# Second-layer attention: softmax normalisation, the interleaving of query projection, attention pairs and output-weight preparation, and one small pad tile

A Trainium2 kernel in Tile, reviewed for correctness before it was run.

## The reference

~~~python
import math
import jax, jax.numpy as jnp
from jax import lax
import numpy as np
D_MODEL = 1024
BATCH = 1
SEQ = 256
DEPTH = 2
N_A_LAYERS = (DEPTH + 1) // 2
N_B_LAYERS = DEPTH - N_A_LAYERS
HEAD_DIM = 64
MEM_HEADS = 4
MEM_WIDTH = MEM_HEADS * HEAD_DIM
PRIMARY_WIDTH = D_MODEL - MEM_WIDTH
B_HEADS = PRIMARY_WIDTH // HEAD_DIM
CONV_CH = PRIMARY_WIDTH
CONV_WIDTH = 31
D_FF = 256 * ((8 * D_MODEL // 3 + 255) // 256)
MOBA_BLOCK = 256
MOBA_TOPK = 3
Q_CHUNK = 16
ROPE_THETA = 500000.0
ROPE_DIM = HEAD_DIM // 4
EPS = 1e-6
kernel_name = 'conformer_conv_moba_yoco_hybrid'
def rms_norm(x, g):
    xf = x.astype(jnp.float32)
    y = xf * lax.rsqrt(jnp.mean(xf * xf, axis=-1, keepdims=True) + EPS)
    return (y * g.astype(jnp.float32)).astype(x.dtype)
def layer_norm(x, g, b):
    xf = x.astype(jnp.float32)
    xc = xf - jnp.mean(xf, axis=-1, keepdims=True)
    y = xc * lax.rsqrt(jnp.mean(xc * xc, axis=-1, keepdims=True) + EPS)
    return (y * g.astype(jnp.float32) + b.astype(jnp.float32)).astype(x.dtype)
def swiglu(x, w_gate, w_up, w_down):
    return (jax.nn.silu(x @ w_gate) * (x @ w_up)) @ w_down
def partial_rope(x, positions):
    half = ROPE_DIM // 2
    inv_freq = 1.0 / (ROPE_THETA ** (jnp.arange(0, ROPE_DIM, 2, dtype=jnp.float32) / ROPE_DIM))
    ang = positions.astype(jnp.float32)[..., None] * inv_freq
    cos = jnp.cos(ang)[:, :, None, :]
    sin = jnp.sin(ang)[:, :, None, :]
    xr = x[..., :ROPE_DIM].astype(jnp.float32)
    x1, x2 = xr[..., :half], xr[..., half:]
    rot = jnp.concatenate([x1 * cos - x2 * sin, x2 * cos + x1 * sin], axis=-1)
    return jnp.concatenate([rot.astype(x.dtype), x[..., ROPE_DIM:]], axis=-1)
def conformer_conv(u, dw_kernel, dw_bias, ln_g, ln_b):
    a, gate = jnp.split(u, 2, axis=-1)
    h = a * jax.nn.sigmoid(gate)
    h = lax.conv_general_dilated(h, dw_kernel.astype(h.dtype), window_strides=(1,),
                                 padding=[(CONV_WIDTH - 1, 0)],
                                 dimension_numbers=('NWC', 'WIO', 'NWC'),
                                 feature_group_count=CONV_CH) + dw_bias
    return jax.nn.silu(layer_norm(h, ln_g, ln_b))
def memory_attention(q, mem_n, w_mem_kv, q_g, k_g):
    B, S = q.shape[:2]
    M = mem_n.shape[1]
    k, v = jnp.split(mem_n @ w_mem_kv, 2, axis=-1)
    k = rms_norm(k.reshape(B, M, MEM_HEADS, HEAD_DIM), k_g)
    v = v.reshape(B, M, MEM_HEADS, HEAD_DIM)
    q = rms_norm(q.reshape(B, S, MEM_HEADS, HEAD_DIM), q_g)
    logits = jnp.einsum('bshd,bmhd->bhsm', q, k).astype(jnp.float32) * (HEAD_DIM ** -0.5)
    p = jax.nn.softmax(logits, axis=-1).astype(v.dtype)
    return jnp.einsum('bhsm,bmhd->bshd', p, v).reshape(B, S, MEM_WIDTH)
def shared_moba_kv(h, positions, kv_norm_g, w_kv, k_norm_g):
    B, S, _ = h.shape
    k, v = jnp.split(rms_norm(h, kv_norm_g) @ w_kv, 2, axis=-1)
    k = partial_rope(rms_norm(k.reshape(B, S, B_HEADS, HEAD_DIM), k_norm_g), positions)
    v = v.reshape(B, S, B_HEADS, HEAD_DIM)
    n_blocks = -(-S // MOBA_BLOCK)
    pad = n_blocks * MOBA_BLOCK - S
    def to_blocks(t):
        t = jnp.pad(t, ((0, 0), (0, pad), (0, 0), (0, 0)))
        return t.reshape(B, n_blocks, MOBA_BLOCK, B_HEADS, HEAD_DIM).transpose(0, 3, 1, 2, 4)
    k_blocks = to_blocks(k)
    v_blocks = to_blocks(v)
    k_mean = jnp.mean(k_blocks.astype(jnp.float32), axis=3).astype(k_blocks.dtype)
    return k_blocks, v_blocks, k_mean
def moba_attention(q, k_blocks, v_blocks, k_mean):
    B, S, H, Dh = q.shape
    n_blocks = k_blocks.shape[2]
    topk = min(MOBA_TOPK, n_blocks)
    n_chunks = S // Q_CHUNK
    scale = Dh ** -0.5
    q_chunks = q.reshape(B, n_chunks, Q_CHUNK, H, Dh).transpose(1, 0, 3, 2, 4)
    b_idx = jnp.arange(B)[:, None, None, None]
    h_idx = jnp.arange(H)[None, :, None, None]
    def chunk_attend(args):
        q_c, c = args
        start = c * Q_CHUNK
        own = start // MOBA_BLOCK
        gate = jnp.einsum('bhqd,bhnd->bhqn', q_c, k_mean).astype(jnp.float32)
        gate = jnp.where(jnp.arange(n_blocks) < own, gate, -jnp.inf)
        _, sel = lax.top_k(gate, topk)
        valid = jnp.arange(topk) < own
        k_sel = k_blocks[b_idx, h_idx, sel]
        v_sel = v_blocks[b_idx, h_idx, sel]
        k_own = lax.dynamic_index_in_dim(k_blocks, own, axis=2, keepdims=False)
        v_own = lax.dynamic_index_in_dim(v_blocks, own, axis=2, keepdims=False)
        s_sel = jnp.einsum('bhqd,bhqnjd->bhqnj', q_c, k_sel).astype(jnp.float32) * scale
        s_sel = jnp.where(valid[:, None], s_sel, -jnp.inf)
        s_own = jnp.einsum('bhqd,bhjd->bhqj', q_c, k_own).astype(jnp.float32) * scale
        q_pos = start + jnp.arange(Q_CHUNK)
        k_pos = own * MOBA_BLOCK + jnp.arange(MOBA_BLOCK)
        s_own = jnp.where(k_pos[None, :] <= q_pos[:, None], s_own, -jnp.inf)
        logits = jnp.concatenate([s_sel.reshape(B, H, Q_CHUNK, topk * MOBA_BLOCK), s_own], axis=-1)
        p = jax.nn.softmax(logits, axis=-1).astype(v_blocks.dtype)
        p_sel = p[..., :topk * MOBA_BLOCK].reshape(B, H, Q_CHUNK, topk, MOBA_BLOCK)
        p_own = p[..., topk * MOBA_BLOCK:]
        return (jnp.einsum('bhqnj,bhqnjd->bhqd', p_sel, v_sel)
                + jnp.einsum('bhqj,bhjd->bhqd', p_own, v_own))
    out = lax.map(chunk_attend, (q_chunks, jnp.arange(n_chunks)))
    return out.transpose(1, 0, 3, 2, 4).reshape(B, S, H * Dh)
def setup_inputs(seed: int = 0) -> dict:
    key = jax.random.key(seed)
    it = iter(jax.random.split(key, 64))
    def w(shape, fan_in):
        return jax.random.normal(next(it), shape, jnp.float32) * fan_in ** -0.5
    def gain(shape):
        return 1.0 + 0.01 * jax.random.normal(next(it), shape, jnp.float32)
    def bias(shape):
        return 0.01 * jax.random.normal(next(it), shape, jnp.float32)
    x = jax.random.normal(next(it), (BATCH, SEQ, D_MODEL), jnp.float32)
    mem = jax.random.normal(next(it), (BATCH, 256, D_MODEL), jnp.float32)
    offsets = jax.random.randint(next(it), (BATCH, 1), 0, 8192, dtype=jnp.int32)
    positions = (offsets + jnp.arange(SEQ, dtype=jnp.int32)[None, :]).astype(jnp.int32)
    return {
        'x': x, 'mem': mem, 'positions': positions,
        'ffn1_norm_g': gain((DEPTH, D_MODEL)),
        'ffn1_w_gate': w((DEPTH, D_MODEL, D_FF), D_MODEL),
        'ffn1_w_up': w((DEPTH, D_MODEL, D_FF), D_MODEL),
        'ffn1_w_down': w((DEPTH, D_FF, D_MODEL), D_FF),
        'mix_norm_g': gain((DEPTH, D_MODEL)),
        'mem_norm_g': gain((DEPTH, D_MODEL)),
        'w_mem_kv': w((DEPTH, D_MODEL, 2 * MEM_WIDTH), D_MODEL),
        'mem_q_norm_g': gain((DEPTH, HEAD_DIM)),
        'mem_k_norm_g': gain((DEPTH, HEAD_DIM)),
        'w_o': w((DEPTH, PRIMARY_WIDTH + MEM_WIDTH, D_MODEL), PRIMARY_WIDTH + MEM_WIDTH),
        'ffn2_norm_g': gain((DEPTH, D_MODEL)),
        'ffn2_w_gate': w((DEPTH, D_MODEL, D_FF), D_MODEL),
        'ffn2_w_up': w((DEPTH, D_MODEL, D_FF), D_MODEL),
        'ffn2_w_down': w((DEPTH, D_FF, D_MODEL), D_FF),
        'a_w_in': w((N_A_LAYERS, D_MODEL, 2 * CONV_CH + MEM_WIDTH), D_MODEL),
        'a_dw_kernel': w((N_A_LAYERS, CONV_WIDTH, 1, CONV_CH), CONV_WIDTH),
        'a_dw_bias': bias((N_A_LAYERS, CONV_CH)),
        'a_ln_g': gain((N_A_LAYERS, CONV_CH)),
        'a_ln_b': bias((N_A_LAYERS, CONV_CH)),
        'kv_norm_g': gain((D_MODEL,)),
        'w_kv': w((D_MODEL, 2 * PRIMARY_WIDTH), D_MODEL),
        'k_norm_g': gain((HEAD_DIM,)),
        'b_w_in': w((N_B_LAYERS, D_MODEL, PRIMARY_WIDTH + MEM_WIDTH), D_MODEL),
        'b_q_norm_g': gain((N_B_LAYERS, HEAD_DIM)),
    }
def reference(x, mem, positions, ffn1_norm_g, ffn1_w_gate, ffn1_w_up, ffn1_w_down,
              mix_norm_g, mem_norm_g, w_mem_kv, mem_q_norm_g, mem_k_norm_g, w_o,
              ffn2_norm_g, ffn2_w_gate, ffn2_w_up, ffn2_w_down,
              a_w_in, a_dw_kernel, a_dw_bias, a_ln_g, a_ln_b,
              kv_norm_g, w_kv, k_norm_g, b_w_in, b_q_norm_g):
    B, S, _ = x.shape
    h = x
    shared_kv = None
    for layer in range(DEPTH):
        if layer == N_A_LAYERS:
            shared_kv = shared_moba_kv(h, positions, kv_norm_g, w_kv, k_norm_g)
        h = h + 0.5 * swiglu(rms_norm(h, ffn1_norm_g[layer]), ffn1_w_gate[layer],
                             ffn1_w_up[layer], ffn1_w_down[layer])
        hn = rms_norm(h, mix_norm_g[layer])
        if layer < N_A_LAYERS:
            u = hn @ a_w_in[layer]
            primary = conformer_conv(u[..., :2 * CONV_CH], a_dw_kernel[layer], a_dw_bias[layer],
                                     a_ln_g[layer], a_ln_b[layer])
            q_mem = u[..., 2 * CONV_CH:]
        else:
            j = layer - N_A_LAYERS
            u = hn @ b_w_in[j]
            q = rms_norm(u[..., :PRIMARY_WIDTH].reshape(B, S, B_HEADS, HEAD_DIM), b_q_norm_g[j])
            k_blocks, v_blocks, k_mean = shared_kv
            primary = moba_attention(partial_rope(q, positions), k_blocks, v_blocks, k_mean)
            q_mem = u[..., PRIMARY_WIDTH:]
        mem_out = memory_attention(q_mem, rms_norm(mem, mem_norm_g[layer]), w_mem_kv[layer],
                                   mem_q_norm_g[layer], mem_k_norm_g[layer])
        h = h + jnp.concatenate([primary, mem_out], axis=-1) @ w_o[layer]
        h = h + 0.5 * swiglu(rms_norm(h, ffn2_norm_g[layer]), ffn2_w_gate[layer],
                             ffn2_w_up[layer], ffn2_w_down[layer])
    return h
_drawn_inputs = setup_inputs
def setup_inputs(seed=0):
    import zlib
    import numpy as np
    out = dict(_drawn_inputs(seed))
    spreads = {}
    factors = {'ffn1_norm_g': 8.0,
     'mix_norm_g': 8.0,
     'mem_norm_g': 8.0,
     'mem_q_norm_g': 8.0,
     'mem_k_norm_g': 8.0,
     'ffn2_norm_g': 8.0,
     'a_dw_bias': 35.936,
     'a_ln_g': 64.0,
     'a_ln_b': 64.0,
     'kv_norm_g': 34.272,
     'k_norm_g': 35.813,
     'b_q_norm_g': 38.359}
    for name, (base, spread) in spreads.items():
        noise = np.random.default_rng([zlib.crc32(name.encode()), seed]).standard_normal(out[name].shape)
        drawn = base * np.exp(spread * noise) if base else spread * noise
        out[name] = __import__('jax').numpy.asarray(drawn.astype(out[name].dtype))
    for name, factor in factors.items():
        out[name] = (out[name] * factor).astype(out[name].dtype)
    return out
~~~

## The kernel before

This version passed the check below.

Parts that the change does not touch are left out, as marked.

~~~python
from contextlib import ExitStack
import numpy as np
import concourse.bass as bass
import concourse.tile as tile
from concourse import mybir
from concourse._compat import with_exitstack
F32 = mybir.dt.float32
F32R = mybir.dt.float32r
BF16 = mybir.dt.bfloat16
I32 = mybir.dt.int32
AF = mybir.ActivationFunctionType
ALU = mybir.AluOpType
AX = mybir.AxisListType
P = 128
DM = 1024
KD = DM // P
SEQ = 256
NT = SEQ // P
DFF = 2816
KF = DFF // P
HD = 64
MEM_HEADS = 4
MW = MEM_HEADS * HD
PW = DM - MW
BH = PW // HD
NPAIR = BH // 2
CC = PW // P
TAPS = 31
PAD = TAPS - 1
ROT = 16
HALF = ROT // 2
EPS = 1e-6
SCALE = HD ** -0.5
CH = 2048
HC = 1024
NB = 2 * MW
WARM = 12
MASKED = 1e30
SPLIT_CHUNKS = 2
DVE_TAPS = (14, 31, 0, 31, 18)
POOL_TAPS = (17, 0, 31, 0, 13)
HALF_CH = P // 2
SHIFTS = (TAPS + 1) // 2
PADH = PAD // 2
MEM_AT = 9
FIRST_CAT = 3
TURN_AT = 3
MADE_AT = (4, 6, 8)
BEHIND = 4
SLACK = 64
HOMES = {"ahs": 64, "bhs": 64, "chs": 64, "dhs": 64, "my0": 192, "by0": 192, "ay0": 128, "cat0": 128, "cat1": 128}
Q_AT = 6
CNR_AT = 4
INV_FREQ = [float.fromhex(h) for h in (
    "0x1.0000000000000p+0", "0x1.8d27600000000p-3", "0x1.3411900000000p-5", "0x1.ddee9e0000000p-8",
    "0x1.72ba420000000p-10", "0x1.1f91f00000000p-12", "0x1.be21880000000p-15", "0x1.5a0f4e0000000p-17")]
TWO_PI = 6.283185307179586
PI_1 = 6.28125
PI_2 = 0.0019340515136718750
PI_3 = TWO_PI - PI_1 - PI_2
ROUND = 12582912.0
V_FFN1, V_MIX, V_MEM, V_FFN2, V_KV = 0, 16, 32, 48, 64
V_TAP = 72
V_CB = V_TAP + CC * TAPS
V_LG = V_CB + CC
V_LB = V_LG + CC
V_PP = V_LB + CC
V_PB = V_PP + 4 * SHIFTS
NV = V_PB + 2
G_MQ, G_MK, G_K, G_Q = 0, 2, 4, 5
NG = 6
C_ID, C_MASK, C_FREQ = 0, P, 3 * P
NCONST = 3 * P + HALF
@with_exitstack
def tile_kernel(ctx: ExitStack, tc: tile.TileContext, w, xT, memT, pos, vec, hg, const, out):
    nc = tc.nc
    yp = ctx.enter_context(tc.tile_pool(name="yp", bufs=2))
    cp = ctx.enter_context(tc.tile_pool(name="cp", bufs=1))
    wp = ctx.enter_context(tc.tile_pool(name="wp", bufs=3))
    tp = ctx.enter_context(tc.tile_pool(name="tp", bufs=2))
    op = ctx.enter_context(tc.tile_pool(name="op", bufs=4))
    hp_ = ctx.enter_context(tc.tile_pool(name="hp", bufs=1))
    ps = ctx.enter_context(tc.tile_pool(name="ps", bufs=2, space=bass.MemoryType.PSUM))
    cst = cp.tile([P, NCONST], F32, name="cst")
    vt = cp.tile([P, NV], F32, name="vt")
    gt = cp.tile([P, NG * HD], F32, name="gt")
    pt = cp.tile([P, NT], I32, name="pt")
    x = cp.tile([P, KD, SEQ], F32, name="x")
    mT = cp.tile([P, KD, SEQ], F32, name="mT", tag="t8k")
    ident = cst[:, C_ID:C_ID + P]
    busy = cp.tile([P, 512], BF16, name="busy")
    nc.vector.memset(busy, 1.0)
    pw = ps.tile([P, 512], F32, name="pw", tag="sc", bufs=2)
    for i in range(WARM):
        nc.tensor.matmul(pw, busy[:, :P], busy, start=True, stop=True)
    onec = cp.tile([P, 1], F32, name="onec")
    nc.vector.memset(onec, 1.0 / DM)
    warm = cp.tile([P, 1], F32, name="warm")
    nc.scalar.dma_start(vt[:, :V_TAP], vec[:, :V_TAP])
    raw0 = wp.tile([P, CH], F32, name="raw0", tag="raw", bufs=3)
    q = HC // 2
    for tiles, cols in ((slice(0, 1), slice(0, q)), (slice(1, 2), slice(q, HC)), (slice(2, 4), slice(HC, CH)),
                        (slice(4, KD), None)):
        nc.sync.dma_start(x[:, tiles], xT[:, tiles])
        if cols is not None:
            nc.sync.dma_start(raw0[:, cols], w[0][:, cols])
    nc.scalar.activation(warm, onec, AF.Silu)
    onel = cp.tile([P, 1], F32, name="onel")
    nc.vector.memset(onel, 1.0 / PW)
    onem = cp.tile([P, P], F32, name="onem")
    nc.vector.memset(onem, 1.0 / PW)
    mhalf = cp.tile([P, 16], F32, name="mhalf")
    nc.vector.memset(mhalf, -0.5)
    state = {"flip": False, "chunk": 0, "half": 0, "raw": None, "order": "", "last": {}}
    def behind(i, other):
        tc.add_manual_dep(i.ins, other.ins.name,
                          mybir.DependencyInfo(mybir.DependencyClass.NoSync, mybir.DependencyReason.DATA),
                          reason="issue order")
    def in_order(engine, i):
        last = state["last"].get(engine)
        if engine in state["order"] and last is not None:
            behind(i, last)
        state["last"][engine] = i
        return i
    def tables(func):
        behind(nc.scalar.activation(warm, onec, func), state["func"])
    def mmul(*a, **k):
        return in_order("P", nc.tensor.matmul(*a, **k))
    def transp(*a, **k):
        in_order("P", nc.tensor.transpose(*a, **k))
    def load_chunk(n):
        if n == 0:
            return raw0
        raw = wp.tile([P, CH], F32, name=f"raw{n}", tag="raw", bufs=3)
# ... lines 135 to 144 left out
    def half_hi():
# ... lines 146 to 149 left out
        wh = op.tile([P, HC], F32R, name=f"wh{n}_{h}", tag="wh", bufs=4)
        wl = op.tile([P, HC], F32R, name=f"wl{n}_{h}", tag="wl", bufs=4)
        state["chunk"], state["half"] = (n, 1) if h == 0 else (n + 1, 0)
        q = HC // 2 if n < 2 else HC
        parts = [slice(c, c + q) for c in range(0, HC, q)]
        def hi(s):
            state["act"] = nc.scalar.activation(wh[:, s], raw[:, s], AF.Copy)
            return state["act"]
        def lo(s):
            state["dve"] = nc.vector.tensor_tensor(wl[:, s], raw[:, s], wh[:, s].bitcast(F32), op=ALU.subtract)
            return state["dve"]
        return wh, wl, parts, hi, lo
    def half_chunk():
        wh, wl, parts, hi, lo = half_hi()
        for s in parts:
            hi(s)
            lo(s)
        return wh, wl
    def tiles_of(n_half):
        for n in range(n_half):
            wh, wl = half_chunk()
            for i in range(8):
                yield wh[:, i * P:(i + 1) * P], wl[:, i * P:(i + 1) * P]
    def mm3(o, wt, y, k, first, last, **kw):
        h, l = wt
# ... lines 175 to 178 left out
    def mm_run(jobs, y, low_first=False):
        passes = []
        for o, wt, k in jobs:
            passes.append((o, wt[0], y[:, k].rearrange("p a s -> p (a s)")))
        for o, wt, k in jobs:
            passes.append((o[:, :SEQ], wt[1], y[:, k, 0]))
        return passes[len(jobs):] + passes[:len(jobs)] if low_first else passes
    def mm_passes(passes, first=True, last=True):
        for i, (o, w_, y_) in enumerate(passes):
            mmul(o, w_, y_, start=first and i == 0, stop=last and i == len(passes) - 1, skip_group_check=True)
    def next_turn():
        state["flip"] = not state["flip"]
        return not state["flip"]
    def mm_group(o, y):
        for k, wt in enumerate(tiles_of(1)):
            mm3(o[:, :SEQ], wt, y, k, k == 0, k == KD - 1)
    def mm_group2(o, y):
        mm_passes(mm_run([(o, wt, k) for k, wt in enumerate(tiles_of(1))], y, next_turn()))
    def both_halves(name, o, tag):
        c = tp.tile([P, SEQ], F32, name=name + "c", tag="cvq")
        nc.scalar.activation(c, o[:, SEQ:], AF.Copy)
        a = tp.tile([P, SEQ], F32, name=name, tag=tag)
        nc.vector.tensor_tensor(a, o[:, :SEQ], c, op=ALU.add)
        return a
    def mm3_tok(o, wh, wl, y, t, k, c, first, last, **kw):
        s = slice(t * P, (t + 1) * P)
        i = mmul(o, y[:, k, 0, s], wh[:, c], start=first, stop=False, **kw)
        mmul(o, y[:, k, 0, s], wl[:, c], start=False, stop=False, **kw)
        mmul(o, y[:, k, 1, s], wh[:, c], start=False, stop=last, **kw)
        return i
    def psum(name, tag="mm", bufs=4):
        return ps.tile([P, 512], F32, name=name, tag=tag, bufs=bufs)
# ... lines 211 to 213 left out
    def y_tiles(name):
        return at_home(yp.tile([P, KD * 2 * SEQ + SLACK], F32R, name=name, tag="y"), name)
    def y_both(name):
        whole = at_home(yp.tile([P, KD * 2 * SEQ + SLACK], F32, name=name + "w", tag="y"), name)
# ... lines 218 to 236 left out
    def square_sum(name, acc, src, first, adder=nc.gpsimd):
        if first:
            nc.scalar.activation(acc, src, AF.Square)
        else:
            sq = tp.tile([P, SEQ], F32, name=name, tag="sq")
            nc.scalar.activation(sq, src, AF.Square)
            adder.tensor_tensor(acc, acc, sq, op=ALU.add)
    def mean_cols(name, acc):
# ... lines 245 to 247 left out
        v = tp.tile([P, NT], F32, name=name + "v", tag="rv")
# ... lines 249 to 251 left out
    def rstd_cols(name, acc):
        v = mean_cols(name, acc)
        r = tp.tile([P, NT], F32, name=name, tag="rc", bufs=3)
        nc.gpsimd.tensor_tensor(r, v, mhalf[:, :NT], op=ALU.pow)
        return r
    def query_eps(name, v):
        e = cp.tile([P, NT], F32, name=name, tag="qe")
        nc.vector.tensor_scalar(e, v, HD * EPS, None, op0=ALU.mult)
        return e
    def bcast_rows(name, r):
# ... lines 262 to 265 left out
        rb = tp.tile([P, SEQ], F32, name=name, tag="rb")
# ... lines 267 to 271 left out
    def new_acc(name):
        return tp.tile([P, SEQ], F32, name=name, tag="acc")
    def ffn(name, y, acc, nexts, store=False, both=False, hook=None, after=None, hook_down=None, rb=None):
        hs = at_home(hp_.tile([P, KF * 2 * SEQ + SLACK], F32R, name=name + "hs", tag="hs"), name + "hs")
        first = acc is None
        for j in range(KF):
# ... lines 278 to 281 left out
            if first and j == 0:
# ... lines 283 to 292 left out
                sq = cp.tile([P, KD, SEQ], F32, name="sq0", tag="kv")
# ... lines 294 to 322 left out
            s = tp.tile([P, SEQ], F32, name=f"{name}s{j}", tag="s")
# ... lines 324 to 333 left out
        for m in range(KD):
# ... lines 335 to 351 left out
            else:
                d = tp.tile([P, SEQ], F32, name=f"{name}d{m}", tag="g")
# ... lines 354 to 366 left out
    def heads_norm(name, t, n):
        sq = tp.tile([P, MW], F32, name=name + "q", tag="sq")
        nc.scalar.activation(sq[:, :n * HD], t, AF.Square)
        ms = tp.tile([P, 4], F32, name=name + "m", tag="ms")
        nc.vector.tensor_reduce(ms[:, :n], sq[:, :n * HD].rearrange("p (h d) -> p h d", d=HD), axis=AX.X, op=ALU.add)
        return ms
    def rope(name, q3, t):
        n = q3.shape[1]
        a = tp.tile([P, 4, ROT], F32, name=name + "a", tag="ra")
        b = tp.tile([P, 4, ROT], F32, name=name + "b", tag="rbb")
# ... lines 377 to 390 left out
    def proj(name, y, *uses):
        os_ = [psum(f"{name}{t}") for t in range(NT)]
        n = MW * len(uses)
        per = HC // n
        for k0 in range(0, KD, per):
            wh, wl = half_chunk()
            for t in range(NT):
                for i in range(per):
                    k = k0 + i
                    mm3_tok(os_[t][:, :n], wh, wl, y, t, k, slice(i * n, (i + 1) * n), k == 0, k == KD - 1)
        for t in range(NT):
            for i, use in enumerate(uses):
                use(t, os_[t][:, i * MW:(i + 1) * MW])
    def proj_q(name, y, use):
        o = psum(name)
        first = []
        def half(t):
            return o[:, t * MW:(t + 1) * MW]
        def begun(i, k, t):
            if k == 0:
                if t:
                    behind(i, first[0])
                first.append(i)
        if isinstance(y, tuple):
            raw = raw_chunk()
            for k in range(KD):
                for t in range(NT):
                    begun(mmul(half(t), y[1][:, k, t * P:(t + 1) * P], raw[:, k * MW:(k + 1) * MW],
                               start=k == 0 and t == 0, stop=k == KD - 1, skip_group_check=True), k, t)
        else:
            per = HC // MW
            for k0 in range(0, KD, per):
                wh, wl = half_chunk()
                for t in range(NT):
                    for i in range(per):
                        k = k0 + i
                        begun(mm3_tok(half(t), wh, wl, y, t, k, slice(i * MW, (i + 1) * MW), k == 0 and t == 0,
                                      k == KD - 1, skip_group_check=True), k, t)
                yield
        use(o)
        yield
    def keys(name, r, g, dst, pair0, rot, defer=None):
        def use(t, o):
            tt = tp.tile([P, MW], F32, name=f"{name}t{t}", tag="tok")
            nc.scalar.activation(tt, o, AF.Copy, scale=r[:, t:t + 1])
            ms = heads_norm(f"{name}s{t}", tt, 4)
            v = tp.tile([P, 4], F32, name=f"{name}v{t}", tag="hv")
            nc.vector.tensor_scalar(v, ms, 1.0 / HD, EPS, op0=ALU.mult, op1=ALU.add)
            rk = tp.tile([P, 4], F32, name=f"{name}r{t}", tag="hr")
            nc.gpsimd.tensor_tensor(rk, v, mhalf[:, :4], op=ALU.pow)
            t3 = tt.rearrange("p (h d) -> p h d", d=HD)
            nc.vector.tensor_tensor(t3, t3, rk[:, :, None].to_broadcast([P, 4, HD]), op=ALU.mult)
            nc.gpsimd.tensor_tensor(t3, t3, gain_b(g, 4), op=ALU.mult)
            if rot:
                rope(f"{name}o{t}", t3, t)
# ... lines 446 to 449 left out
            else:
                defer.append(turn)
        return use
    def values(name, r, dst, col0):
# ... lines 454 to 456 left out
    def queries(name, e, g, dst, pair0, rot, scaler, turns):
        nh = NT * 4
        def use(o):
            sq = tp.tile([P, NT * MW], F32, name=f"{name}q", tag="sq2", bufs=1)
            nc.scalar.activation(sq, o, AF.Square)
            ms = tp.tile([P, nh], F32, name=f"{name}m", tag="ms2")
            nc.vector.tensor_reduce(ms, sq.rearrange("p (h d) -> p h d", d=HD), axis=AX.X, op=ALU.add)
            qg = tp.tile([P, NT * MW], F32, name=f"{name}t", tag="tok2")
            q3 = qg.rearrange("p (h d) -> p h d", d=HD)
            nc.vector.tensor_tensor(q3, o.rearrange("p (h d) -> p h d", d=HD), gain_b(g, nh), op=ALU.mult)
            v = tp.tile([P, nh], F32, name=f"{name}v", tag="hv2")
            nc.vector.tensor_tensor(v.rearrange("p (t h) -> p t h", t=NT), ms.rearrange("p (t h) -> p t h", t=NT),
                                    e[:, :, None].to_broadcast([P, NT, 4]), op=ALU.add)
            c = tp.tile([P, nh], F32, name=f"{name}c", tag="hr2")
            nc.gpsimd.tensor_tensor(c, v, mhalf[:, :nh], op=ALU.pow)
            if rot:
                rope_both(f"{name}o", qg.rearrange("p (t h d) -> p t h d", t=NT, d=HD))
            scaler.tensor_tensor(q3, q3, c[:, :, None].to_broadcast([P, nh, HD]), op=ALU.mult)
            def turn(t):
                return to_heads_T(f"{name}p{t}", qg[:, t * MW:(t + 1) * MW], dst, pair0, t,
                                  "aux" if turns is None else "sc")
            for t in range(NT):
                if turns is None:
                    turn(t)
                else:
                    turns.append(lambda t=t: turn(t))
        return use
    def rope_both(name, q4):
        a = tp.tile([P, NT, 4, ROT], F32, name=name + "a", tag="ra2", bufs=1)
        b = tp.tile([P, NT, 4, ROT], F32, name=name + "b", tag="rb2", bufs=1)
        def table(t, cols):
            return t[:, :, None, cols].to_broadcast([P, NT, 4, cols.stop - cols.start])
        lo, hi, both = slice(0, HALF), slice(HALF, ROT), slice(0, ROT)
        nc.vector.tensor_tensor(a, q4[:, :, :, both], table(cosT, both), op=ALU.mult)
        nc.vector.tensor_tensor(b[:, :, :, lo], q4[:, :, :, hi], table(sinT, lo), op=ALU.mult)
        nc.vector.tensor_tensor(b[:, :, :, hi], q4[:, :, :, lo], table(sinT, hi), op=ALU.mult)
        nc.vector.tensor_tensor(q4[:, :, :, both], a, b, op=ALU.add)
    def attend_pair(name, qT, kT, v, vcol0, pair, causal, tag, done, o_tag=("mm", 4), copies="AV"):
        hs = [slice(e * HD, (e + 1) * HD) for e in range(2)]
        S = [psum(f"{name}s{e}", *(("mm", 4) if tag == "mm" else ("sc", 2))) for e in range(2)]
        spans = ((0, P), (P, 3 * P)) if causal else ((0, SEQ), (SEQ, 2 * SEQ))
        width = spans[1][1]
        opened = []
        for t, (lo, hi) in enumerate(spans):
            for e in range(2):
                i = mmul(S[e][:, lo:hi], qT[hs[e], pair, t * P:(t + 1) * P], kT[hs[e], pair, :hi - lo],
                         start=True, stop=True)
                if t:
                    behind(i, opened[e])
                opened.append(i)
        yield
        nb = [tp.tile([P, NT], F32, name=f"{name}n{e}", tag="nb", bufs=4) for e in range(2)]
        for e in range(2):
            if causal:
                for t, (lo, hi) in enumerate(spans):
                    in_order("V", nc.vector.tensor_tensor_reduce(
                        S[e][:, lo:hi], S[e][:, lo:hi], cst[:, C_MASK + 2 * P - (hi - lo):C_MASK + 2 * P],
                        1.0, MASKED, ALU.add, ALU.min, nb[e][:, t:t + 1]))
            else:
                in_order("V", nc.vector.tensor_reduce(nb[e], S[e].rearrange("p (t k) -> p t k", t=NT), axis=AX.X,
                                                      op=ALU.min))
        yield
        pr = [tp.tile([P, 512], F32, name=f"{name}p{e}", tag="pr", bufs=4) for e in range(2)]
        sm = tp.tile([P, 2 * NT], F32, name=f"{name}u", tag="sm", bufs=4)
        for e in range(2):
            for t, (lo, hi) in enumerate(spans):
                state["func"] = in_order("A", nc.scalar.activation(
                    pr[e][:, lo:hi], S[e][:, lo:hi], AF.Exp, bias=nb[e][:, t:t + 1], scale=-1.0,
                    accum_out=sm[:, e * NT + t:e * NT + t + 1]))
        yield
        rs = tp.tile([P, 2 * NT], F32, name=f"{name}rs", tag="rs", bufs=4)
        for e in range(2):
            r = slice(e * NT, (e + 1) * NT)
            if not causal:
                in_order("V", nc.vector.reciprocal(rs[:, r], sm[:, r]))
            elif e == 0:
                in_order("V", nc.vector.reciprocal(rs, sm))
            for t, (lo, hi) in enumerate(spans):
                q = rs[:, e * NT + t:e * NT + t + 1]
                if causal:
                    in_order("G", nc.gpsimd.tensor_scalar(pr[e][:, lo:hi], pr[e][:, lo:hi], q, None, op0=ALU.mult))
                else:
                    in_order("V", nc.vector.tensor_scalar(pr[e][:, lo:hi], pr[e][:, lo:hi], q, None, op0=ALU.mult))
        yield
        pp = [psum(f"{name}pp{e}", "aux", 2) for e in range(2)]
        if causal:
            blocks = ((0, 0), (P, P), (2 * P, 2 * P))
        else:
            blocks = ((0, 0), (P, 2 * P), (2 * P, P), (3 * P, 3 * P))
        for e in range(2):
            for src, dst in blocks:
                transp(pp[e][:, dst:dst + P], pr[e][:, src:src + P], ident)
        yield
        pT = [tp.tile([P, 512], F32, name=f"{name}t{e}", tag="pT") for e in range(2)]
        for e in range(2):
            if copies[e] == "A":
                in_order("A", nc.scalar.activation(pT[e][:, :width], pp[e][:, :width], AF.Copy))
            else:
                in_order("V", nc.vector.tensor_copy(pT[e][:, :width], pp[e][:, :width]))
        yield
        o = psum(name + "o", *o_tag)
        vc = [slice(vcol0 + e * HD, vcol0 + (e + 1) * HD) for e in range(2)]
        for e in range(2):
            mmul(o[hs[e], :SEQ], v[:, 0, vc[e]], pT[e][:, :SEQ], start=True, stop=False)
        for e in range(2):
            if causal:
                mmul(o[hs[e], P:SEQ], v[:, 1, vc[e]], pT[e][:, SEQ:SEQ + P], start=False, stop=True)
            else:
                mmul(o[hs[e], :SEQ], v[:, 1, vc[e]], pT[e][:, SEQ:], start=False, stop=True)
        yield
        done(o[:, :SEQ])
        yield
    def to_cat(cat, kc):
        def done(o):
            state["func"] = in_order("A", nc.scalar.activation(cat[:, kc, 0], o, AF.Copy))
            in_order("V", nc.vector.tensor_tensor(cat[:, kc, 1], o, cat[:, kc, 0].bitcast(F32), op=ALU.subtract))
        return done
    def to_whole(dst, i):
        def done(o):
            in_order("A", nc.scalar.activation(dst[:, i], o, AF.Copy))
        return done
    def go(head, n):
# ... lines 579 to 585 left out
    def mem_kv(layer, y, rm):
        kT = cp.tile([P, 2, SEQ], F32, name=f"mk{layer}", tag="mk")
        v = cp.tile([P, NT, MW], F32, name=f"mv{layer}", tag="mv")
        proj(f"mkv{layer}", y, keys(f"mk{layer}", rm, G_MK + layer, kT, 0, False), values(f"mv{layer}", rm, v, 0))
        return kT, v
    def mem_kv_steps(name, mw, *uses):
        os_ = [psum(f"{name}{t}") for t in range(NT)]
        n = MW * len(uses)
        per = CH // n
        for k0 in range(0, KD, per):
            raw = raw_chunk()
            for t in range(NT):
                for i in range(per):
# ... lines 599 to 601 left out
                    if k == KD - 1:
                        for u, use in enumerate(uses):
                            use(t, os_[t][:, u * MW:(u + 1) * MW])
                    yield
    def out_sums(name):
        o = []
        for m in range(0, KD, 2):
            po = psum(f"{name}o{m}")
            o += [po[:, :SEQ], po[:, SEQ:]]
            yield o
    def out_first(i, m):
        if m % 2:
# ... lines 614 to 620 left out
    def out_proj(name, cat, g, it):
        for m, o in zip(range(0, KD, 2), out_sums(name)):
            if m:
                yield
            for i in (m, m + 1):
                out_first(mm3(o[i], next(it), cat, CC, i == m, False, skip_group_check=True), i)
        for m in range(KD):
            mm3(o[m], next(it), cat, CC + 1, False, False, skip_group_check=True)
        yield
        ys = y_tiles(name + "y")
        acc = new_acc(name + "acc")
        for m in range(KD):
            for k in range(CC):
                mm3(o[m], next(it), cat, k, False, k == CC - 1, skip_group_check=True)
            out_end(m, o, ys, acc, g, name)
        yield ys, acc
    y = y_tiles("y0")
    for k in range(KD):
        scaled_split(y, x[:, k], k, V_FFN1, k % 2 == 0)
    kv0 = []
    def prepare(j):
# ... lines 642 to 654 left out
        nc.vector.tensor_tensor(ident2, ident[:, :HALF_CH], ident[:, HALF_CH:], op=ALU.add)
        for g, n in ((G_MQ, 2), (G_Q, 1)):
            gn = gt[:, g * HD:(g + n) * HD]
            nc.vector.tensor_scalar(gn, gn, -1.0, None, op0=ALU.mult)
        posf = cp.tile([P, NT], F32, name="posf")
        nc.vector.tensor_copy(posf, pt)
        ang = cp.tile([P, NT, HALF], F32, name="ang")
        for i in range(NT):
            nc.vector.tensor_scalar(ang[:, i], cst[:, C_FREQ:C_FREQ + HALF], posf[:, i:i + 1], None, op0=ALU.mult)
        for shift, dst in ((0.25, cosT), (0.0, sinT)):
            kk = tp.tile([P, NT, HALF], F32, name="kk", tag="kk")
            nc.vector.tensor_scalar(kk, ang, 1.0 / TWO_PI, shift, op0=ALU.mult, op1=ALU.add)
            nc.vector.tensor_scalar(kk, kk, ROUND, ROUND, op0=ALU.add, op1=ALU.subtract)
            rr = tp.tile([P, NT, HALF], F32, name="rr", tag="rr")
# ... lines 669 to 679 left out
    macc = tp.tile([P, SEQ], F32, name="macc", tag="macc", bufs=1)
    def square_tiles():
        sq = cp.tile([P, KD, SEQ], F32, name="sqm", tag="kv")
# ... lines 683 to 690 left out
    cosT = cp.tile([P, NT, ROT], F32, name="cosT")
    sinT = cp.tile([P, NT, ROT], F32, name="sinT")
    rm = cp.tile([P, NT], F32, name="rm")
    diag = cp.tile([P, 2, SHIFTS, P], F32, name="diag", tag="kv")
    ident2 = cp.tile([P, HALF_CH], F32, name="ident2")
# ... lines 696 to 701 left out
    hc = hp_.tile([P, KF * 2 * SEQ + SLACK], F32, name="hc", tag="hs")
# ... lines 703 to 717 left out
    def glu_in(c):
        pa, pg = psum(f"ca{c}"), psum(f"cg{c}")
        if c == 0:
# ... lines 721 to 731 left out
            r = tp.tile([P, NT], F32, name="cnr", tag="rc", bufs=3)
# ... lines 733 to 748 left out
    def glu_out(c, pa, pg):
        with tc.high_priority():
            g = tp.tile([P, SEQ], F32, name=f"cgs{c}", tag="g")
            nc.vector.tensor_tensor(g, pg[:, :SEQ], rr["b"], op=ALU.mult)
            s = tp.tile([P, SEQ], F32, name=f"cs{c}", tag="s")
            state["func"] = nc.scalar.activation(s, g, AF.Sigmoid)
            a = tp.tile([P, SEQ], F32, name=f"cas{c}", tag="h")
# ... lines 756 to 767 left out
    def conv(c):
        nd, np_ = DVE_TAPS[c], POOL_TAPS[c]
        bi = bias[c]
        if np_:
            nc.scalar.activation(cv[:, c], win(c, nd), AF.Identity, scale=tap[c][nd], bias=bias[c])
            for i in range(nd + 1, nd + np_):
                q = tp.tile([P, SEQ], F32, name=f"cq{c}_{i}", tag="cvq")
# ... lines 775 to 787 left out
    qT = cp.tile([P, 2, SEQ], F32, name="q0T", tag="q0T")
# ... lines 789 to 809 left out
    for g in range(2):
        for p in range(2):
            r = slice(p * HALF_CH, (p + 1) * HALF_CH)
            dst = cv[g * HALF_CH:(g + 1) * HALF_CH, CC - 1].rearrange("p (t q) -> p q t", q=2)[:, p]
            nc.scalar.activation(dst, last[r, g * P:(g + 1) * P], AF.Identity, bias=vt[r, V_PB + g:V_PB + g + 1])
    state["order"] = "PVA"
    kvs = cp.tile([P, (2 * NPAIR + 4) * SEQ], F32, name="kvs", tag="kv")
    kTs = kvs[:, :NPAIR * SEQ].rearrange("p (a s) -> p a s", a=NPAIR)
    vs = kvs[:, NPAIR * SEQ:2 * NPAIR * SEQ].rearrange("p (t c) -> p t c", t=NT)
    kv1 = (kvs[:, 2 * NPAIR * SEQ:(2 * NPAIR + 2) * SEQ].rearrange("p (a s) -> p a s", a=2),
           kvs[:, (2 * NPAIR + 2) * SEQ:].rearrange("p (t c) -> p t c", t=NT))
    mem_turns = []
    mem1 = mem_kv_steps("mkv1", my1, keys("mk1", rm, G_MK + 1, kv1[0], 0, False, mem_turns), values("mv1", rm, kv1[1], 0))
    def A(i):
        return in_order("A", i)
    def V(i):
        return in_order("V", i)
    go(mem1, 6)
    for turn in turns:
        behind(scaled[-BEHIND], turn())
    go(mem1, 2)
    go(pairs[0], 1)
    go(pairs[1], 1)
    go(mem1, 2)
    pm = psum("lnm", "aux", 2)
    by_end = (5, 0, 1, 2, 3, 4)
    for c in by_end:
        mmul(pm[:, :SEQ], onem, cv[:, c], start=c == by_end[0], stop=c == by_end[-1])
    for pair in pairs:
        go(pair, 2)
    go(pairs[0], 1)
    mean = tp.tile([P, SEQ], F32, name="mean", tag="macc", bufs=1)
    V(nc.vector.tensor_copy(mean, pm[:, :SEQ]))
    go(mem1, 4)
    go(pairs[0], 1)
    go(mem1, 2)
    pv = psum("lnv", "sc", 2)
    for c in range(CC):
# ... lines 848 to 850 left out
        for i in range(NT):
            mmul(pv[:, i * P:(i + 1) * P], sq[:, i * P:(i + 1) * P], onem, start=c == 0 and i == 0, stop=c == CC - 1,
                 skip_group_check=True)
    A(nc.scalar.activation(warm, onec, AF.Silu))
    go(pairs[1], 1)
    go(pairs[0], 2)
    vc = tp.tile([P, NT], F32, name="lnvc", tag="rv")
    V(nc.vector.tensor_scalar(vc, pv[:, :SEQ].rearrange("p (i s) -> p i s", i=NT)[:, :, 0], EPS, None, op0=ALU.add))
    rl = tp.tile([P, NT], F32, name="lnr", tag="rc", bufs=3)
    nc.gpsimd.tensor_tensor(rl, vc, mhalf[:, :NT], op=ALU.pow)
    go(pairs[1], 1)
    go(pairs[0], 1)
    raw_m = raw_chunk()
    *_, o = out_sums("oa")
    def mem_rows(k, ms=range(KD)):
        for m in ms:
            c = (k * KD + m) * P
            i = mmul(o[m], raw_m[:, c:c + P], whole[:, k], start=k == 0 and m % 2 == 0, stop=False,
                     skip_group_check=True)
            if k == 0:
                out_first(i, m)
    mem_rows(0, range(KD - 2))
    halves = [half_hi() for _ in range(FIRST_CAT)]
    def high(i):
        A(halves[i][3](halves[i][2][0]))
    def low(i):
        V(halves[i][4](halves[i][2][0]))
    high(0)
    go(pairs[1], 1)
    rlb = psum("lnbp", "sc", 2)
    for i in range(NT):
        transp(rlb[:, i * P:(i + 1) * P], rl[:, i:i + 1].to_broadcast([P, P]), ident)
    high(1)
    low(0)
    go(pairs[1], 2)
    mem_rows(0, range(KD - 2, KD))
    mem_rows(1)
# ... lines 888 to 890 left out
    def z_of(c):
        ln[c] = tp.tile([P, SEQ], F32, name=f"lz{c}", tag="g")
        V(nc.vector.tensor_tensor(ln[c], cv[:, c], rlb[:, :SEQ], op=ALU.mult))
    def silu_of(c):
        p_ = tp.tile([P, SEQ], F32, name=f"lp{c}", tag="s")
# ... lines 896 to 901 left out
    for c in range(CC):
# ... lines 903 to 906 left out
        if c == 2:
            high(2)
            low(2)
    for k, (wh, wl, *_) in enumerate(halves):
        for m in range(KD):
            s = slice(m * P, (m + 1) * P)
            mm3(o[m], (wh[:, s], wl[:, s]), cat, k, False, False, skip_group_check=True)
        if k < NT:
            mem_turns[k]()
    state["order"] = ""
    ys = y_tiles("oay")
    acc = new_acc("oaacc")
    it = tiles_of(CC - FIRST_CAT)
    for m in range(KD):
        for k in range(FIRST_CAT, CC):
            mm3(o[m], next(it), cat, k, False, k == CC - 1, skip_group_check=True)
        out_end(m, o, ys, acc, V_FFN2, "oa")
    y = ys
    (ykv, y), acc = ffn("b", y, acc, (V_KV, V_FFN1 + KD))
    rkv, rows = norm_stats("rkv", acc)
    kuse = [keys(f"sk{i}", rkv, G_K, kTs, 2 * i, True) for i in range(3)]
    vuse = [values(f"sv{i}", rkv, vs, i * MW) for i in range(3)]
    proj("kv0", ykv, kuse[0], kuse[1])
    proj("kv1", ykv, kuse[2], vuse[0])
    proj("kv2", ykv, vuse[1], vuse[2])
    (y,), acc = ffn("c", y, acc, (V_MIX + KD,), after=AF.Exp, rb=rows)
    re = query_eps("rqe", mean_cols("rq", acc))
    qT = cp.tile([P, KD, SEQ], F32, name="q1T", tag="t8k")
    cat = y_tiles("cat1")
    kT, v = kv1
    mq = qT[:, NPAIR:]
    pairs = [attend_pair(f"am1{i}", mq, kT, v, i * P, i, False, "mm" if i % 2 else "sc", to_cat(cat, CC + i),
                         copies="AA") for i in range(2)]
    pairs += [attend_pair(f"ab{i}", qT, kTs, vs, i * P, i, True, "mm" if i % 2 else "sc", to_cat(cat, i),
                          copies="AA") for i in range(NPAIR)]
    for q in (proj_q("mq1", y, queries("mq1", re, G_MQ + 1, qT, NPAIR, False, nc.gpsimd, None)),
              proj_q("bq0", y, queries("bq0", re, G_Q, qT, 0, True, nc.gpsimd, None)),
              proj_q("bq1", y, queries("bq1", re, G_Q, qT, 2, True, nc.gpsimd, None))):
        go(q, 3)
    state["order"] = "PVAG"
    state["last"] = {}
    go(pairs[0], 3)
    turns = []
    last_q = proj_q("bq2", y, queries("bq2", re, G_Q, qT, 4, True, nc.gpsimd, turns))
    go(last_q, 1)
    go(pairs[0], 1)
    go(pairs[1], 2)
    go(pairs[0], 2)
    go(pairs[1], 1)
    go(last_q, 1)
    made = [half_hi() for _ in MADE_AT]
    def make(i):
        *_, parts, hi, lo = made[i]
        in_order("A", hi(parts[0]))
        in_order("V", lo(parts[0]))
    def out_tiles():
        for wh, wl, *_ in made:
            for i in range(8):
                yield wh[:, i * P:(i + 1) * P], wl[:, i * P:(i + 1) * P]
        yield from tiles_of(KD - len(made))
    oproj = out_proj("ob", cat, V_FFN2 + KD, out_tiles())
    n = len(pairs)
    go(pairs[1], 1)
    go(pairs[2], 2)
    go(last_q, 1)
    go(pairs[0], 2)
    for p in range(1, n + 1):
        if 1 < p < n:
            go(pairs[p], 1)
        if p + 2 < n:
            go(pairs[p + 2], 2)
        if p + 1 < n:
            go(pairs[p + 1], 1)
        if p == TURN_AT:
            for turn in turns:
                in_order("A", turn())
        if p > 1:
            go(pairs[p - 1], 2)
        if p < n:
            go(pairs[p], 2)
        if p in MADE_AT:
            make(MADE_AT.index(p))
        if p >= n - 2:
            next(oproj)
    tables(AF.Silu)
    state["order"] = ""
    next(oproj)
    y, acc = next(oproj)
    ffn("d", y, acc, (), store=True)
    assert state["chunk"] * CH * P == w.shape[0] * CH * P, state
def _pack_weights(np_, d):
    parts = []
    def a_tiles(m, ks, ncol):
        return m.reshape(ks, P, ncol, P).transpose(1, 2, 0, 3)
    def chunks(t):
        t = t.reshape(P, -1, CH)
        parts.append(t.transpose(1, 0, 2))
    def pair(m0, m1, n):
        a, b = a_tiles(m0, KD, n), a_tiles(m1, KD, n)
        chunks(np_.stack([a, b], axis=2))
    def blocks(m, n):
        return m.reshape(KD, P, m.shape[1] // n, n).transpose(1, 2, 0, 3)
    def cols(m, n=NB):
# ... lines 1010 to 1015 left out
    def ffn_kv(which, layer, memory):
        pair(d[f"{which}_w_gate"][layer], d[f"{which}_w_up"][layer], KF)
        if memory:
            up = parts.pop()
            cols(d["w_mem_kv"][layer])
            kv = parts.pop()
            parts.append(np_.concatenate([up[:MEM_AT], kv, up[MEM_AT:]], axis=0))
        chunks(a_tiles(d[f"{which}_w_down"][layer], KF, KD))
    ffn_kv("ffn1", 0, True)
    head = parts[0][:2].reshape(2, P, 2, KD, P).transpose(1, 3, 0, 2, 4).reshape(P, 2, CH)
    parts[0] = np_.concatenate([head.transpose(1, 0, 2), parts[0][2:]], axis=0)
    w_in = d["a_w_in"][0]
    pair(w_in[:, :PW], w_in[:, PW:2 * PW], CC)
    up = parts.pop()
    cols(w_in[:, 2 * PW:], MW)
    q = parts.pop()
    parts.append(np_.concatenate([up[:Q_AT], q, up[Q_AT:]], axis=0))
    cols(d["w_mem_kv"][1])
    out_w(d["w_o"][0], FIRST_CAT)
# ... lines 1035 to 1040 left out
    ffn_kv("ffn2", 1, False)
    return np_.ascontiguousarray(np_.concatenate(parts, axis=0))
def _pack_vectors(np_, d):
    def c(v):
        return v.reshape(-1, P).T
    parts = []
    for n in ("ffn1_norm_g", "mix_norm_g", "mem_norm_g", "ffn2_norm_g"):
        parts += [c(d[n][0]), c(d[n][1])]
    parts.append(c(d["kv_norm_g"]))
    taps = d["a_dw_kernel"][0, :, 0, :]
    parts.append(taps.reshape(TAPS, CC, P).transpose(2, 1, 0).reshape(P, CC * TAPS))
    parts += [c(d["a_dw_bias"][0]), c(d["a_ln_g"][0]), c(d["a_ln_b"][0])]
    last = np_.zeros((HALF_CH, 2, 2 * SHIFTS + 2), np_.float32)
    last[:, :, 1:1 + TAPS] = taps[:, -P:].reshape(TAPS, 2, HALF_CH).transpose(2, 1, 0)
    i = np_.arange(SHIFTS)[None, :, None] * 2 + np_.arange(2)[:, None, None] - np_.arange(2)[None, None, :] + 1
    t = last[:, :, i]
    parts.append(t.transpose(2, 0, 1, 3, 4).reshape(P, 4 * SHIFTS))
    parts.append(np_.tile(d["a_dw_bias"][0][-P:].reshape(2, HALF_CH).T, (2, 1)))
    return np_.ascontiguousarray(np_.concatenate(parts, axis=1))
def _constants(np_):
    c = np_.zeros((P, NCONST), np_.float32)
# ... lines 1062 to 1066 left out
def kernel(**inputs):
    import concourse.bacc as bacc
    from concourse.bass_utils import run_bass_kernel_spmd
    d = {k: np.asarray(v) for k, v in inputs.items()}
    def tr(a):
# ... lines 1072 to 1084 left out
    args = [nc.dram_tensor(f"in_{n}", a.shape, mybir.dt.from_np(a.dtype), kind="ExternalInput").ap()
            for n, a in arrays.items()]
    out = nc.dram_tensor("out", (KD, P, SEQ), F32, kind="ExternalOutput").ap()
    with tile.TileContext(nc, schedule_with_timeline_sim=True) as tc:
        tile_kernel(tc, *args, out)
    r = run_bass_kernel_spmd(nc, [{f"in_{n}": a for n, a in arrays.items()}], core_ids=[0])
# ... lines 1091 to 1093 left out
~~~

## The change

The change shortens the second layer's attention phase. In the causal pairs, one GpSimd multiply per head scales all three 128-column blocks with a broadcast reciprocal, replacing two per-span multiplies, and half of the causal pairs copy one transposed tile on the Vector engine. The first attention pair now starts before the last queries of `bq1` are normalised. Two of the three prepared output-projection half chunks are split earlier, where ScalarE and VectorE would otherwise wait, and a small pad tile moves the later addresses.

~~~diff
--- before.py
+++ after.py
@@ -44,9 +44,9 @@
 PADH = PAD // 2
 MEM_AT = 9
 FIRST_CAT = 3
 TURN_AT = 3
-MADE_AT = (4, 6, 8)
+MADE = 3
 BEHIND = 4
 SLACK = 64
 HOMES = {"ahs": 64, "bhs": 64, "chs": 64, "dhs": 64, "my0": 192, "by0": 192, "ay0": 128, "cat0": 128, "cat1": 128}
 Q_AT = 6
@@ -104,8 +104,10 @@
         nc.sync.dma_start(x[:, tiles], xT[:, tiles])
         if cols is not None:
             nc.sync.dma_start(raw0[:, cols], w[0][:, cols])
     nc.scalar.activation(warm, onec, AF.Silu)
+    pad = tp.tile([P, 16], F32, name="pad", tag="pad", bufs=1)
+    nc.gpsimd.memset(pad, 0.0)
     onel = cp.tile([P, 1], F32, name="onel")
     nc.vector.memset(onel, 1.0 / PW)
     onem = cp.tile([P, P], F32, name="onem")
     nc.vector.memset(onem, 1.0 / PW)
@@ -516,28 +518,29 @@
                 in_order("V", nc.vector.tensor_reduce(nb[e], S[e].rearrange("p (t k) -> p t k", t=NT), axis=AX.X,
                                                       op=ALU.min))
         yield
         pr = [tp.tile([P, 512], F32, name=f"{name}p{e}", tag="pr", bufs=4) for e in range(2)]
-        sm = tp.tile([P, 2 * NT], F32, name=f"{name}u", tag="sm", bufs=4)
+        sm = tp.tile([P, 2, NT], F32, name=f"{name}u", tag="sm", bufs=4)
         for e in range(2):
             for t, (lo, hi) in enumerate(spans):
                 state["func"] = in_order("A", nc.scalar.activation(
                     pr[e][:, lo:hi], S[e][:, lo:hi], AF.Exp, bias=nb[e][:, t:t + 1], scale=-1.0,
-                    accum_out=sm[:, e * NT + t:e * NT + t + 1]))
+                    accum_out=sm[:, e, t:t + 1]))
         yield
-        rs = tp.tile([P, 2 * NT], F32, name=f"{name}rs", tag="rs", bufs=4)
-        for e in range(2):
-            r = slice(e * NT, (e + 1) * NT)
-            if not causal:
-                in_order("V", nc.vector.reciprocal(rs[:, r], sm[:, r]))
-            elif e == 0:
-                in_order("V", nc.vector.reciprocal(rs, sm))
-            for t, (lo, hi) in enumerate(spans):
-                q = rs[:, e * NT + t:e * NT + t + 1]
-                if causal:
-                    in_order("G", nc.gpsimd.tensor_scalar(pr[e][:, lo:hi], pr[e][:, lo:hi], q, None, op0=ALU.mult))
-                else:
-                    in_order("V", nc.vector.tensor_scalar(pr[e][:, lo:hi], pr[e][:, lo:hi], q, None, op0=ALU.mult))
+        rs = tp.tile([P, 2, NT + 1], F32, name=f"{name}rs", tag="rs", bufs=4)
+        if causal:
+            in_order("V", nc.vector.reciprocal(rs[:, :, :NT], sm))
+            in_order("V", nc.vector.reciprocal(rs[:, :, NT:], sm[:, :, NT - 1:]))
+            for e in range(2):
+                p3 = pr[e][:, :width].rearrange("p (b k) -> p b k", k=P)
+                in_order("G", nc.gpsimd.tensor_tensor(p3, p3, rs[:, e, :, None].to_broadcast([P, NT + 1, P]),
+                                                      op=ALU.mult))
+        else:
+            for e in range(2):
+                in_order("V", nc.vector.reciprocal(rs[:, e, :NT], sm[:, e]))
+                for t, (lo, hi) in enumerate(spans):
+                    in_order("V", nc.vector.tensor_scalar(pr[e][:, lo:hi], pr[e][:, lo:hi], rs[:, e, t:t + 1], None,
+                                                          op0=ALU.mult))
         yield
         pp = [psum(f"{name}pp{e}", "aux", 2) for e in range(2)]
         if causal:
             blocks = ((0, 0), (P, P), (2 * P, 2 * P))
@@ -937,39 +940,48 @@
     mq = qT[:, NPAIR:]
     pairs = [attend_pair(f"am1{i}", mq, kT, v, i * P, i, False, "mm" if i % 2 else "sc", to_cat(cat, CC + i),
                          copies="AA") for i in range(2)]
     pairs += [attend_pair(f"ab{i}", qT, kTs, vs, i * P, i, True, "mm" if i % 2 else "sc", to_cat(cat, i),
-                          copies="AA") for i in range(NPAIR)]
-    for q in (proj_q("mq1", y, queries("mq1", re, G_MQ + 1, qT, NPAIR, False, nc.gpsimd, None)),
-              proj_q("bq0", y, queries("bq0", re, G_Q, qT, 0, True, nc.gpsimd, None)),
-              proj_q("bq1", y, queries("bq1", re, G_Q, qT, 2, True, nc.gpsimd, None))):
-        go(q, 3)
+                          copies="AV" if i % 2 else "AA") for i in range(NPAIR)]
+    qs = [proj_q("mq1", y, queries("mq1", re, G_MQ + 1, qT, NPAIR, False, nc.gpsimd, None)),
+          proj_q("bq0", y, queries("bq0", re, G_Q, qT, 0, True, nc.gpsimd, None)),
+          proj_q("bq1", y, queries("bq1", re, G_Q, qT, 2, True, nc.gpsimd, None))]
+    for q, steps in zip(qs, (3, 3, 2)):
+        go(q, steps)
+    turns = []
+    qs.append(proj_q("bq2", y, queries("bq2", re, G_Q, qT, 4, True, nc.gpsimd, turns)))
     state["order"] = "PVAG"
     state["last"] = {}
-    go(pairs[0], 3)
-    turns = []
-    last_q = proj_q("bq2", y, queries("bq2", re, G_Q, qT, 4, True, nc.gpsimd, turns))
-    go(last_q, 1)
+    def make():
+        made.append(half_hi())
+        *_, parts, hi, lo = made[-1]
+        return (lambda: in_order("A", hi(parts[0]))), (lambda: in_order("V", lo(parts[0])))
+    made = []
     go(pairs[0], 1)
+    go(qs[3], 1)
+    high0, low0 = make()
+    high0()
+    low0()
+    go(pairs[0], 1)
+    go(qs[2], 1)
+    go(pairs[0], 2)
     go(pairs[1], 2)
     go(pairs[0], 2)
+    high1, low1 = make()
+    high1()
+    low1()
     go(pairs[1], 1)
-    go(last_q, 1)
-    made = [half_hi() for _ in MADE_AT]
-    def make(i):
-        *_, parts, hi, lo = made[i]
-        in_order("A", hi(parts[0]))
-        in_order("V", lo(parts[0]))
+    go(qs[3], 1)
     def out_tiles():
         for wh, wl, *_ in made:
             for i in range(8):
                 yield wh[:, i * P:(i + 1) * P], wl[:, i * P:(i + 1) * P]
-        yield from tiles_of(KD - len(made))
+        yield from tiles_of(KD - MADE)
     oproj = out_proj("ob", cat, V_FFN2 + KD, out_tiles())
     n = len(pairs)
     go(pairs[1], 1)
     go(pairs[2], 2)
-    go(last_q, 1)
+    go(qs[3], 1)
     go(pairs[0], 2)
     for p in range(1, n + 1):
         if 1 < p < n:
             go(pairs[p], 1)
@@ -983,10 +995,11 @@
         if p > 1:
             go(pairs[p - 1], 2)
         if p < n:
             go(pairs[p], 2)
-        if p in MADE_AT:
-            make(MADE_AT.index(p))
+        if p == n:
+            for step in make():
+                step()
         if p >= n - 2:
             next(oproj)
     tables(AF.Silu)
     state["order"] = ""
~~~

## The check

The check is the build for the chip, then a run in the instruction-level simulator with its race detector on. The run must end, and the outputs must be finite and agree with the reference within bounds. The ways it can end:

A. it passes
B. a data race: two accesses to the same memory (SBUF, PSUM or DRAM) that nothing orders, a PSUM bank conflict among them
C. a semaphore race: a wait that different increments can meet, or an increment or clear that is not ordered with a wait and can change what the wait sees
D. deadlock or hang: instructions wait on each other for ever, whether the build finds the cycle, the simulator stops, or the run times out
E. NaN or inf turns up in an output or on the way
F. wrong values: finite, but they differ from the reference by more than the check allows
G. a read of memory that was never written or still holds another tile's data, or an access out of bounds
H. the build refuses the kernel: no space, an operand or instruction that the hardware rules do not allow, or a check of the builder such as low-precision accumulation
I. the chip stops the program with an error

## The review, before the run

**Least trusted: the order in which the weight stream is consumed.** Weights are not addressed by name. `half_hi()` hands out the next half chunk and advances the cursor: `state["chunk"], state["half"] = (n, 1) if h == 0 else (n + 1, 0)`. Every caller must therefore run in the order packed by `_pack_weights`, and the diff has no hunk there.

`proj_q` with a plain `y` has `per = HC // MW` = 4. It calls `half_chunk()` twice, yielding after each, then yields once more after `use(o)`. `y` is not a tuple here, because `ffn("c", ...)` leaves `both=False` and the callers step each projection three times.

Number the halves from `mq1`.

- Before: mq1 took S0–S1, bq0 S2–S3, bq1 S4–S5 and bq2 S6–S7. Then `made = [half_hi() for _ in MADE_AT]` took S8–S10 and `tiles_of` took S11–S15. That version passed, so this is the packed order.
- After: the `(3, 3, 2)` steps still use S0–S5, and `go(qs[3], 1)` takes S6.
- The first `make()` then calls `half_hi()` and receives S7, the second half of bq2's weights.
- The second `make()` receives S8, and only then does the next `go(qs[3], 1)` run, receiving S9.
- The third `make()` at `p == n` receives S10, and the tail is S11–S15 again.

Three halves are misplaced:

- bq2 multiplies k = 4..7 of `y` by output-projection weights (S9), so the queries of heads 8–11 are wrong.
- `out_tiles()` supplies S7, query weights, where `out_proj` expects the tiles for `cat` row `CC`.
- It supplies S8, the tiles for row `CC`, where row `CC + 1` is expected.

All halves have the same shape and dtype, and the total count is unchanged. The closing `assert state["chunk"] * CH * P == ...` still holds, and no dependency check can see the mix-up.

The size is not marginal. The key and query gains are about 36 to 38, so softmax is sharp, and wrong queries select other keys in 4 of 12 heads. Values carry a gain near 34. Two of the eight row blocks of the output projection also use wrong weights. Queries are normalised and the exponent is shifted by the row minimum of the negated scores, so everything stays finite.

**Normalisation.** `sm` is `[P, 2, NT]`, and each column is written by one `accum_out`. In the causal case `rs[:, :, :NT]` and `rs[:, :, NT:]` give [1/s0, 1/s1, 1/s1] per head. `width` is 384, so `p3` is [128, 3, 128]; block 0 belongs to span 0 and blocks 1–2 to span 1. Correct. The non-causal branch leaves `rs[:, :, 2]` unwritten and never reads it.

**Operands.** A GpSimd `tensor_tensor` with an inner broadcast already exists in `queries`. All operands are in SBUF, so GpSimd's lack of PSUM access (the Trainium skill, "PSUM — Partial Sum Buffer") is respected.

**PSUM slots.** `mm` has 4: the three finished projections and bq2's `o` fit. Pair 1's two score tiles then take freed slots while bq2's `o` is still held. `sc` holds pair 0's scores until its exponentials end. `aux` serves bq1's turns, then pair 0's transposes. No cycle found.

**SBUF slots.** `wh` and `wl` have 4 each. Two made halves, bq2's second half and the third made half fit, and older slots are released by earlier matmuls. `raw` with 3 covers the chunks in use.

**Engine order.** `high0` and `low0` need only the DMA and an old slot. bq1's transposes follow bq2's first matmuls without depending on later work. The new edges are acyclic.

**Lazy list.** `out_tiles` iterates `made` while it grows. The third entry is appended at p = 8, before the first 16 tiles are used up. Safe.

**Copies and pad.** The `"AV"` copies read different banks. The pad adds 64 bytes per partition, and a failure for space is unlikely.

Chances: A 4%, B 1%, C 1%, D 4%, E 1%, F 86%, G 1%, H 2%, I 0%.

Forecast: F.

## The result

The version gave wrong values.

~~~text
output 0 (1, 256, 1024): relative error 3.516e-01 (under 2e-2 is asked for); farthest at (0, 210, 508): 13.980639457702637 for -97.91798400878906
~~~

## Why

The weights form one stream with no names. A caller of `half_hi()` gets whatever half chunk is next, and the call moves the cursor: `state["chunk"], state["half"] = (n, 1) if h == 0 else (n + 1, 0)`. The order in which the Python code makes these calls must equal the packed order. The change reorders the calls and has no hunk in `_pack_weights`.

In `proj_q`, `per = HC // MW` is 4 and `KD` is 8. Each projection therefore calls `half_chunk()` twice, on its first and second step, and its third step runs `use(o)`. Number the halves from the first one of `mq1`.

| Half | Taken before | Taken after |
|---|---|---|
| 0–5 | mq1, bq0, bq1 | the same |
| 6 | bq2, first step | bq2, first step |
| 7 | bq2, second step | first `make()` |
| 8 | `made[0]` | second `make()` |
| 9 | `made[1]` | bq2, second step |
| 10 | `made[2]` | third `make()` |
| 11–15 | `tiles_of` | the same |

The earlier version passed, so its column gives the packed order. After the change `go(qs[3], 1)` takes half 6. The line `high0, low0 = make()` then takes half 7, which holds the other half of bq2's weights. `high1, low1 = make()` takes half 8, and the next `go(qs[3], 1)` is left with half 9.

Two things follow.

- bq2 multiplies `y[:, 4..7]` by output-projection weights. The queries of heads 8–11 are wrong, so `cat` rows 4 and 5 are wrong.
- `out_proj` takes its first eight tiles for `cat` row `CC` and the next eight for row `CC + 1`. It gets query weights for the first and row `CC`'s weights for the second. Both rows hold the memory attention.

Rows `CC` and `CC + 1` feed every column block `o[m]`, so every output column is affected. That fits an overall relative error of 3.516e-01, with values such as 13.980639457702637 and -97.91798400878906 at the farthest point. Column 508 lies in block m = 3 and points at no single cause.

By reading, nothing before the comparison with the reference could object. All halves have one shape and dtype, each split reads a chunk that its DMA loaded, and the dependencies follow the tiles, not which weights they hold. The total number of halves is unchanged, so the closing `assert state["chunk"] * CH * P == ...` holds.

No repair is shown. One in the kernel is to move both of the first two `make()` calls, with their `high` and `low` steps, below the second `go(qs[3], 1)`. That restores the order 6, 7 for bq2 and 8, 9 for `made`. Not run. It gives up part of the earlier splitting; both splits would still come before p = 4, where the passing version made its first.

A repair that keeps the new schedule is to repack this stretch in `_pack_weights` as old halves 6, 8, 9, 7. Not run. By reading, either would cure this fault, because each makes call order and packed order equal again.

By reading, these parts have nothing to do with it: the `sm` and `rs` shapes, the three-block GpSimd multiply, the `"AV"` copies, `pad`, the replacement of `MADE_AT` by `MADE`, and the lazily growing `made` list. The third `make()` gets half 10, which is the right one.

The evidence does not settle how the error divides between the wrong queries and the wrong output weights. It also does not show whether the rest of the change is correct once the order is restored, since no run separates the parts. The packing lines for this stretch are left out above, so their order is inferred from the version that passed.

## On a chip

The same fault would do harm on a chip: it would give wrong values and would itself raise no error, since wrong weights reach valid matmuls. This rests on the code, where the host-side order of `half_hi()` calls decides which weights each matmul reads; no run on a chip is shown.

## The review in hindsight

The review was right, in both the letter and the cause. The step that decided it was to treat the weight stream as a resource consumed in call order and to number the halves before and after: "The first `make()` then calls `half_hi()` and receives S7, the second half of bq2's weights."

It took the packed order from the version that passed, which closed the gap left by the omitted packing lines. It then checked that the count assertion and the dependency tracking could not see the swap, and that the values would stay finite. These points separated F from the other letters. Its size argument, from the large gains and from two of eight row blocks being wrong, agrees with an error well above the bound.

The repair and the share of each effect were not part of the review, and the run does not settle the shares.

## What to carry to other kernels

Where a kernel takes weights from a sequential stream through a cursor, any reordering of the calls that advance the cursor is a change of data layout. Number the pieces each consumer takes before and after, and look for a matching change in the packer. Equal totals, shapes and dtypes do not show that the order is right: here the run got past the closing count assertion to the comparison of outputs, and the printed result names no race. Generators hide such calls, so count which step of each generator takes a piece.
